# A change to a kernel

A Trainium2 kernel in raw Bass. Each change is traced through the code before it is run; then its result is given, and at the end why.

## The inputs

From the reference program:

~~~python
D_MODEL = 1024
BATCH = 1
SEQ = 512
DEPTH = 1
DEC_BATCH = 8
DEC_SEQ = 16
PAST_LEN = 512
CHUNK = 64
D_CONV = 1024
CONV_W = 3
N_RET_HEADS = 4
RET_DK = 256
RET_DV = 512
D_RET_QK = N_RET_HEADS * RET_DK
D_RET_V = N_RET_HEADS * RET_DV
D_FF = 2816
ROPE_BASE = 10000.0
LN_EPS = 1e-5
GN_EPS = 1e-6
ALPHA = (2 * DEPTH) ** 0.25
BETA = (8 * DEPTH) ** -0.25
SPLITS = (D_CONV, D_CONV, D_CONV, D_RET_QK, D_RET_QK, D_RET_V, D_RET_V, D_MODEL, D_MODEL)
D_IN = sum(SPLITS)
kernel_name = "hybrid_shortconv_retention_macaron_deepnorm_step"
_drawn_inputs = setup_inputs
def setup_inputs(seed: int = 0) -> dict:
    key = jax.random.key(seed)
    ks = jax.random.split(key, 24)
    f32 = jnp.float32
    def nrm(k, shape, scale):
        return jax.random.normal(k, shape, f32) * scale
    def gain(k):
        return 1.0 + nrm(k, (DEPTH, D_MODEL), 0.02)
    def bias(k):
        return nrm(k, (DEPTH, D_MODEL), 0.02)
    col_scale = jnp.concatenate([
        jnp.full((n,), BETA if i in (2, 5) else 1.0, f32) for i, n in enumerate(SPLITS)])
    return {
        "x_prompt": nrm(ks[0], (BATCH, SEQ, D_MODEL), 1.0),
        "x_sample": nrm(ks[1], (DEC_BATCH, DEC_SEQ, D_MODEL), 1.0),
        "cache_conv": nrm(ks[2], (DEPTH, DEC_BATCH, CONV_W - 1, D_CONV), 1.0),
        "state_ret": nrm(ks[3], (DEPTH, DEC_BATCH, N_RET_HEADS, RET_DK, RET_DV), 1.0),
        "ln1_g": gain(ks[4]),
        "ln1_b": bias(ks[5]),
        "ffn1_w_up": nrm(ks[6], (DEPTH, D_MODEL, 2 * D_FF), D_MODEL ** -0.5),
        "ffn1_w_down": nrm(ks[7], (DEPTH, D_FF, D_MODEL), BETA * D_FF ** -0.5),
        "w_in": nrm(ks[8], (DEPTH, D_MODEL, D_IN), D_MODEL ** -0.5) * col_scale,
        "conv_w": nrm(ks[9], (DEPTH, CONV_W, D_CONV), CONV_W ** -0.5),
        "w_conv_br": nrm(ks[10], (DEPTH, D_CONV, D_MODEL), BETA * D_CONV ** -0.5),
        "w_ret_br": nrm(ks[11], (DEPTH, D_RET_V, D_MODEL), BETA * D_RET_V ** -0.5),
        "w_out": nrm(ks[12], (DEPTH, D_MODEL, D_MODEL), BETA * D_MODEL ** -0.5),
        "ln2_g": gain(ks[13]),
        "ln2_b": bias(ks[14]),
        "ffn2_w_up": nrm(ks[15], (DEPTH, D_MODEL, 2 * D_FF), D_MODEL ** -0.5),
        "ffn2_w_down": nrm(ks[16], (DEPTH, D_FF, D_MODEL), BETA * D_FF ** -0.5),
        "ln3_g": gain(ks[17]),
        "ln3_b": bias(ks[18]),
    }
def setup_inputs(seed=0):
    import zlib
    import numpy as np
    out = dict(_drawn_inputs(seed))
    spreads = {}
    factors = {'ln2_g': 2.717, 'ln2_b': 2.836, 'ln3_g': 2.875, 'ln3_b': 2.903}
    for name, (base, spread) in spreads.items():
        noise = np.random.default_rng([zlib.crc32(name.encode()), seed]).standard_normal(out[name].shape)
        drawn = base * np.exp(spread * noise) if base else spread * noise
        out[name] = __import__('jax').numpy.asarray(drawn.astype(out[name].dtype))
    for name, factor in factors.items():
        out[name] = (out[name] * factor).astype(out[name].dtype)
    return out
~~~

## The kernel

This version passes the check below. Parts that the changes do not touch are left out, as marked.

~~~python
from contextlib import ExitStack
import concourse.bass as bass
import numpy as np
from concourse import mybir
D = 1024
NP, NS_, TS = 512, 8, 16
NT = NP + NS_ * TS
TT = NT // 128
PT = NP // 128
HALF = NT // 2
KT = D // 128
D_FF = 2816
# ... lines 13 to 15 left out
H, DK, DV = 4, 256, 512
# ... lines 17 to 20 left out
EARLY = 3
FIRST_UNITS = 4
FIRST_HI = 4
# ... lines 24 to 26 left out
LEAD = 1
# ... lines 28 to 33 left out
SWISH_TILES = 3
# ... lines 35 to 50 left out
def slots():
# ... lines 52 to 74 left out
QUAD_COUNT = (QUADS, len(PROJECTIONS), QUADS)
QUAD_START = (0, QUADS, QUADS + len(PROJECTIONS))
QUAD_GROUP = (4, len(PROJECTIONS), 4)
# ... lines 78 to 97 left out
    return PROJECTIONS[q][0] in ("q", "k") or is_gate(q) or is_swish(q)
def spills(q, parity):
    return sum(is_spilled(p) for p in range(parity, q, 2))
# ... lines 101 to 106 stand in the diff
        self.at = at
    def __call__(self, more=0):
        return self.at + more
    def past(self, n):
        return self.at >= n
    def add(self, k=1):
        self.at += k
A11, S12, A12, S3, A22, S4 = range(6)
SLOT = {A11: 0, S12: 1, A12: 3, S3: 4, A22: 5, S4: 6}
def operand_order(stage):
    order = [(0, what) for what in range(6)]
    quads, group = QUAD_COUNT[stage], QUAD_GROUP[stage]
    for q in range(quads):
        starts, ends = q % group == 0, q % group == group - 1
# ... lines 121 to 129 left out
PLACE = [{item: n for n, item in enumerate(operand_order(stage))} for stage in range(3)]
P1, P6, P7, P4 = range(4)
def chain_order(stage):
    order = []
    quads, group = QUAD_COUNT[stage], QUAD_GROUP[stage]
# ... lines 135 to 174 left out
def build_layer(nc, a):
    f32, f32r = mybir.dt.float32, mybir.dt.float32r
    ALU, ACT = mybir.AluOpType, mybir.ActivationFunctionType
    ctx = ExitStack()
    with ctx:
        def sb(name, shape, dt=f32):
            return ctx.enter_context(nc.sbuf_tensor(name, shape, dt))
        def sem(name):
            return ctx.enter_context(nc.semaphore(name))
        z = sb("z", [128, TT, D])
        xh_at = (nc.sbuf_base + 31) // 32 * 32
        xh = sb("xh", [128, KT, NT], f32r)
        xl_at = (nc.sbuf_base + 31) // 32 * 32
        xl = sb("xl", [128, KT, NT], f32r)
        assert xl_at == xh_at + 4 * KT * NT
        raw_at = (nc.sbuf_base + 31) // 32 * 32
        raw = sb("raw", [128, NSPL, D])
        wl = nc.alloc_sbuf_tensor_at("wl", [128, NSPL, D], f32r, offset=raw_at)
        wh = sb("wh", [128, NSPL, D], f32r)
        ident = sb("ident", [128, 128])
        mv = sb("mv", [128, TT + 1, 2])
        stats = sb("stats", [128, TT + 1, 12])
# ... lines 197 to 203 stand in the diff
        swish_sig = yr[:, 6:8, :]
        slab = (nc.sbuf_base + 31) // 32 * 32
        end = nc.sbuf_base + nc.sbuf_bytes_remaining
        class Region:
            def __init__(self, at=slab):
                self.at = at
            def take(self, name, shape, dt=f32):
                at = self.at
                self.at += -(-4 * int(np.prod(shape[1:])) // 32) * 32
                assert self.at <= end, (name, self.at, end)
                return nc.alloc_sbuf_tensor_at(name, shape, dt, offset=at)
# ... lines 215 to 220 left out
        sig, h32 = fz.take("sig", [128, NT]), fz.take("h32", [128, NT])
# ... lines 222 to 224 left out
        sums_at = fm.at
# ... lines 226 to 230 left out
        hh = fm.take("hh", [128, max(GROUPS), NT], f32r)
        hl = fm.take("hl", [128, max(GROUPS), NT], f32r)
        xin = Region(h_at).take("xin", [128, KT, NT])
        ct = [nc.alloc_sbuf_tensor_at(f"ct{n}", [128, 4, NT], f32, offset=at + 4 * HALF)
              for n, at in enumerate((xh_at, xl_at))]
# ... lines 236 to 242 left out
        hm = Region()
        cos, sin = hm.take("cos", [128, NT]), hm.take("sin", [128, NT])
        ht = hm.take("ht", [128, HT_W])
        state = hm.take("state", [128, 4, 2 * DV])
        og_at = hm.at
        qh, ql = hm.take("qh", [128, 2, NT], f32r), hm.take("ql", [128, 2, NT], f32r)
        kh, kl = hm.take("kh", [128, 2, NT], f32r), hm.take("kl", [128, 2, NT], f32r)
        om = Region(og_at)
        ogh, ogl = om.take("ogh", [128, 4, NT], f32r), om.take("ogl", [128, 4, NT], f32r)
        qx = hm.take("qx", [128, 2, 144])
        gate_r = Region(xh_at).take("gate_r", [128, KT, NT])
        mix = Region(xl_at).take("mix", [128, KT, NT])
        vh_at = hm.at
        vh, vl = hm.take("vh", [128, PT, DV], f32r), hm.take("vl", [128, PT, DV], f32r)
        vs = hm.take("vs", [128, DV])
        kd, on5 = Region(hm.at).take("kd", [128, TT, DK]), hm.take("on5", [128, DV])
# ... lines 259 to 266 stand in the diff
        rot = Region(rot_at).take("rot", [128, 2, NT])
        on = Region(hm.at).take("on", [128, 5, DV])
        qkr = Region(hm.at)
        q_raw, k_raw = qkr.take("q_raw", [128, 2, NT]), qkr.take("k_raw", [128, 2, NT])
        hm.level_with(vh_at)
        sch, scl = hm.take("sch", [128, 1280], f32r), hm.take("scl", [128, 1280], f32r)
        rope = Region(hm.at).take("rope", [128, 2, NT])
        sk = Region(og_at)
        k4 = [sk.take(n, [128, DK], f32r) for n in ("k4h", "k4l")]
        sv = Region(hm.at + 2 * 4 * NT)
        v4 = [sv.take(n, [128, DV], f32r) for n in ("v4h", "v4l")]
        sg = hm.take("sg", [128, 4, NT])
        z_kept = Region(sums_at).take("z_kept", [128, TT, D])
        y = Region(sums_at).take("y", [128, TT, D])
        squares = t32[:, :, 0:D]
        cm = Region(sums_at)
        zh, zl = cm.take("zh", [128, KT, NT], f32r), cm.take("zl", [128, KT, NT], f32r)
        xt = Region(sums_at + 4 * 16 * HALF)
# ... lines 285 to 287 left out
        for n, (raw_at, hi_at) in enumerate(((t_at[1], t_at[2]), (t_at[0], t_at[3]))):
# ... lines 289 to 297 left out
        ps = ctx.enter_context(nc.psum_tensor("ps", [128, 8, 512], f32))
# ... lines 299 to 311 left out
        psum_full, psum_free = sem("psum_full"), sem("psum_free")
        x_in = [sem(f"x_in{n}") for n in range(len(X_PIECES))]
        consts_in, z_in, ln_in, table_in, rope_in, cache_in = (
            sem(n) for n in ("consts_in", "z_in", "ln_in", "table_in", "rope_in", "cache_in"))
# ... lines 316 to 323 left out
        dve_step = sem("dve_step")
# ... lines 325 to 328 left out
        z_kept_in = [sem(f"z_kept_in{t}") for t in range(TT)]
        x_high, x_low, x_kept = sem("x_high"), sem("x_low"), sem("x_kept")
# ... lines 331 to 338 stand in the diff
        state_in = [sem(f"state_in{i}") for i in range(4)]
        state_out = [sem(f"state_out{i}") for i in range(4)]
# ... lines 341 to 345 left out
        def cols(k, w, of):
            return of[:, k * w:(k + 1) * w]
# ... lines 348 to 352 left out
        def quad_slot(of, what):
            at = SLOT[what]
            return of[:, at:at + 2, :] if what == S12 else of[:, at, :]
# ... lines 356 to 363 left out
        def dram_state(t, group, slot, i):
            return a[t][4 * group + slot, bass.ds(i, 1)].rearrange("o (k p) e -> p (o k) e", p=128)
# ... lines 366 to 371 left out
        def gated_parts(n):
            dp, pt = (n // 2, n % 2) if n < 4 else (n - 4, None)
            dvs = slice(2 * dp, 2 * dp + 2)
            if n < 4:
                def part(t):
# ... lines 377 to 383 left out
        U_O1, U_SP, U_T5, U_S1A, U_OUT, U_S1B, U_S0 = 25, 26, 28, 30, 34, 38, 54
        assert U_S0 == U_S1B + 4 + 2 * KT - 4
        assert U_S0 + 8 == HEAD_BANKS
        def slot_free(engine, c):
            if c == FIRST_IN_DEAD[0]:
                engine.wait_ge(chain_full, chained(QUADS - 1, P7))
            elif c in FIRST_IN_DEAD:
                engine.wait_ge(psum_full, HEADS_BANKS + H * HEAD_BANKS)
# ... lines 392 to 394 left out
        def _(sync):
            ck, qk = Count(), Count()
# ... lines 397 to 403 left out
            def load_quad(stage):
# ... lines 405 to 407 left out
                for part, what in ((0, S3), (1, A22)):
# ... lines 409 to 411 left out
                    sync.dma_start(qraw[:, slot, :], a["quads"][2 * n + part]).then_inc(quad_loaded[slot], 16)
# ... lines 413 to 481 left out
            def head_loads(i):
                load(HEAD_CHUNKS - 2)
                sync.wait_ge(psum_full, HEADS_BANKS + i * HEAD_BANKS + U_O0 + 1)
# ... lines 485 to 492 stand in the diff
                head_loads(i)
                load(2)
# ... lines 495 to 497 left out
            sync.wait_ge(psum_full, HEADS_BANKS + (H - 1) * HEAD_BANKS + U_T)
            for n in range(KT // 2):
                ms = slice(2 * n, 2 * n + 2)
                sync.dma_start(gate_r[:, ms, :], a["gate_r"][:, ms, :]).then_inc(gate_r_in[n], 16)
                sync.dma_start(mix[:, ms, :], a["mix"][:, ms, :]).then_inc(mix_in[n], 16)
# ... lines 503 to 516 left out
            assert (ck.at, qk.at) == (CHUNKS, sum(QUAD_COUNT))
        @block.gpsimd
        def _(pool):
            ck, hk, qk = Count(FIRST_HI), Count(FIRST_HI), Count()
# ... lines 521 to 592 left out
            def projections():
                high(ck(4))
# ... lines 595 to 602 left out
                for _ in range(3):
                    sums(1)
                    low()
                for _ in range(len(PROJECTIONS) - 5):
# ... lines 607 to 609 left out
            for _ in range(KT - 1 + H * HEAD_CHUNKS + KT - 1):
                high(ck(2))
# ... lines 612 to 615 left out
            pool.wait_ge(y_biased, 16)
            for t in range(ADDED):
                pool.wait_ge(y_scaled, t + 1)
# ... lines 619 to 625 stand in the diff
                if owed[0]:
                    owed[0] = False
                    ins.then_inc(chunk_used, 1)
                return ins
            def mm3(out, lhs, rhs, start, stop, adds=False):
                mm(out, lhs[1], rhs[0], start, False, adds)
                mm(out, lhs[0], rhs[1], False, False, adds)
                return mm(out, lhs[0], rhs[0], False, stop, adds)
            def bank(n=1):
                b = bk.at % 8
                if bk.past(8):
                    pe.wait_ge(psum_free, bk(n - 8))
                bk.add(n)
                return b
            def chunk():
                s = slot_of(ck.at)
                ck.add()
                if ck() > FIRST_HI:
                    pe.wait_ge(chunk_split, ck(-FIRST_HI))
                elif ck() > 1:
                    pe.wait_ge(first_low, ck(1))
                return s
            def idle_products(n, b):
                for _ in range(n):
                    mm(ps[:, b, 0:HALF], ones[:, 0:128], ones[:, :], True, True)
            def unit(w_of, x_hi, x_lo, kts, x_wait=None):
                b = bank(2)
                for half in range(2):
                    c = slice(half * HALF, (half + 1) * HALF)
                    for k in range(kts):
                        if x_wait:
                            x_wait(half, k)
                        last = mm3(ps[:, (b + half) % 8, 0:HALF], w_of(k), (x_hi[:, k, c], x_lo[:, k, c]),
                                   k == 0, k == kts - 1)
                    last.then_inc(psum_full, 1)
            def by_halves(own, w_ofs, x, kts, before_half, chunk_each=False, before_unit=None,
                          before_k=None):
                for half in range(2):
                    before_half(half)
                    c = slice(half * HALF, (half + 1) * HALF)
                    for u, w_of in enumerate(w_ofs):
                        if before_unit:
                            before_unit(half, u)
                        for k in range(kts):
                            if before_k:
                                before_k(half, u, k)
                            last = mm3(ps[:, (own + 2 * u) % 8 + half, 0:HALF], w_of(k),
                                       (x[0][:, k, c], x[1][:, k, c]), k == 0, k == kts - 1)
                        if half == 1:
                            last.then_inc(psum_full, 2)
# ... lines 676 to 680 left out
            def natural(n_chunks, l_hi, l_lo, before=None, led=None):
                b0 = bk.at - LEAD if led is not None else bk.at
                def product(s, k, t):
# ... lines 684 to 686 left out
                    last = mm3(ps[:, (b0 + t) % 8, :], (l_hi[:, k, tok], l_lo[:, k, tok]),
                               (cols(kk, 512, w_hi(s)), cols(kk, 512, w_lo(s))),
                               k == 0, k == 2 * n_chunks - 1)
                    if k == 2 * n_chunks - 1:
                        last.then_inc(psum_full, 1)
# ... lines 692 to 700 left out
            def out_products():
                b0 = bk.at
                done = {}
                def product(s, half, k, t):
                    at = last_bank(t, half)
                    n = done[t, half] = done.get((t, half), 0) + 1
                    if n == 1:
                        pe.wait_ge(psum_free, b0 + at - 7)
                    tok, kk = slice(t * 128, (t + 1) * 128), k % 2
                    last = mm3(ps[:, (b0 + at) % 8, :], (xh[:, k, tok], xl[:, k, tok]),
                               (cols(kk, 512, w_hi(s)), cols(kk, 512, w_lo(s))), n == 1, n == KT)
                    if n == KT:
                        last.then_inc(psum_full, 1)
# ... lines 714 to 722 left out
                parts = []
# ... lines 724 to 735 left out
            def last_down(led, h0, by_tile):
                b0 = bk.at - LEAD
                done = {(t, 0): 2 for t in range(LEAD)}
                def product(s, half, k, t):
                    at = last_bank(t, half)
                    n = done[t, half] = done.get((t, half), 0) + 1
                    if n == 1:
                        pe.wait_ge(psum_free, b0 + at - 7)
                    tok, kk = slice(t * 128, (t + 1) * 128), k % 2
                    last = mm3(ps[:, (b0 + at) % 8, :], (hh[:, k, tok], hl[:, k, tok]),
                               (cols(kk, 512, w_hi(s)), cols(kk, 512, w_lo(s))), n == 1, n == 4)
                    if n == 4:
                        last.then_inc(psum_full, 1)
# ... lines 749 to 752 left out
                parts = [] if by_tile else [(led, 0, 0)]
# ... lines 754 to 773 left out
            def first_down():
                slots, b0 = [], bk.at
                def product(n, t, k):
                    tok = slice(t * 128, (t + 1) * 128)
                    last = mm3(ps[:, (b0 + n * TT + t) % 8, :], (hh[:, k, tok], hl[:, k, tok]),
                               (cols(k, 512, w_hi(slots[n])), cols(k, 512, w_lo(slots[n]))), k == 0, k == 1)
                    if k == 1:
                        last.then_inc(psum_full, 1)
                wide = [(0, t) for t in range(TT)] + [(1, t) for t in range(8 - TT)]
                for k in range(2):
                    pe.wait_ge(h_ready, hr(k + 1))
# ... lines 785 to 797 left out
            def lead_down():
                pe.wait_ge(h_ready, hr(2))
# ... lines 800 to 806 left out
            def product(bank_at, slot, x, start):
                for k in range(4):
                    last = mm3(ps[:, bank_at, 0:HALF], (cols(k, 128, wqh[:, slot, :]), cols(k, 128, wql[:, slot, :])),
# ... lines 810 to 822 left out
            def quad(n):
# ... lines 824 to 854 left out
                product(w, SLOT[S4], b22, False).then_inc(psum_full, banks_of(n))
# ... lines 856 to 887 left out
            def to_T(pieces):
                for t, q in pieces:
                    b = bank()
                    if q == 0:
                        zr.add()
                        pe.wait_ge(z_ready, zr())
                    for k in range(4):
                        last = nc.tensor.transpose(cols(k, 128, ps[:, transposed_bank(b, t, q), :]),
                                                   cols(4 * q + k, 128, z[:, t, :]), ident[:, :])
                        if owed[0]:
                            owed[0] = False
                            last.then_inc(chunk_used, 1)
                    last.then_inc(psum_full, 1)
# ... lines 901 to 904 left out
            def first_units():
# ... lines 906 to 924 left out
                pe.wait_ge(hi_loaded[s0], 16 * high_loads_of_slot(ck.at))
# ... lines 926 to 950 left out
                pe.wait_ge(hi_loaded[s], 16 * high_loads_of_slot(ck.at))
# ... lines 952 to 959 left out
                for u in range(FIRST_UNITS):
                    pe.wait_ge(x_kept, kept + 2 * EARLY + u + 1)
                    for k in range(KT):
# ... lines 963 to 966 left out
                        last = products(u, 1, k, (0, 0), False, k == KT - 1)
                    last.then_inc(psum_full, 2)
                    owed[0] = True
            def transposed(srcs, done=True):
                b = bank()
                for k, src in enumerate(srcs):
                    last = nc.tensor.transpose(cols(k, 128, ps[:, b, :]), src, ident[:, :])
                    if owed[0]:
                        owed[0] = False
                        last.then_inc(chunk_used, 1)
                last.then_inc(psum_full, 1)
# ... lines 978 to 992 stand in the diff
                    pe.wait_ge(state_in[bb], i * 48 + 16 * (group + 1))
                for d in range(2):
                    for bb in range(4):
                        s = 16 * (4 * group + bb)
                        mm(ps[32 * bb:32 * bb + 32, b, :], qx[:, d, s:s + 32], cols(d, DV, state[:, bb, :]),
                           d == 0, False)
                if group == 0:
                    pe.wait_ge(psum_free, bk(U_O0 - (U_O0 + 1)))
                for bb in range(4):
                    s = SC0[4] + 16 * (4 * group + bb)
                    last = mm(ps[32 * bb:32 * bb + 32, b, :], sc[:, s:s + 32], vs[:, :], False, True)
                last.then_inc(psum_full, 1)
            def head(i):
                u0 = bk.at
# ... lines 1007 to 1010 left out
                for j in range(TT):
                    if j != 4:
                        b = bank()
                    at, q0, n = (0, j * 128, NP - j * 128) if j < 3 else ((j - 3) * 256, (j - 1) * 128, 256)
                    kt = slice(j * 128, (j + 1) * 128)
                    for d in range(2):
                        last = mm3(ps[:, b, at:at + n], (kh[:, d, kt], kl[:, d, kt]),
                                   (qh[:, d, q0:q0 + n], ql[:, d, q0:q0 + n]), d == 0, d == 1)
                    if j != 3:
                        last.then_inc(psum_full, 1)
                assert bk.at - u0 == U_O0
                cross(0, i)
                head_wait()
                for t in range(PT):
                    b = bank()
                    for j in range(t + 1):
                        c = SC0[j] + (t - j) * 128
                        last = mm3(ps[:, b, :], (sch[:, c:c + 128], scl[:, c:c + 128]),
                                   (vh[:, j, :], vl[:, j, :]), j == 0, j == t)
                    last.then_inc(psum_full, 1)
                assert bk.at - u0 == U_G
                unit_of_chunk()
                assert bk.at - u0 == U_T
                pe.wait_ge(psum_free, u0 + U_G)
# ... lines 1035 to 1038 left out
                assert bk.at - u0 == U_SP
                for d in range(2):
                    b = bank()
                    c = slice(d * 128, (d + 1) * 128)
                    for j in range(PT):
                        last = mm3(ps[:, b, :], (knh[:, j, c], knl[:, j, c]), (vh[:, j, :], vl[:, j, :]),
                                   j == 0, j == PT - 1)
                    last.then_inc(psum_full, 1)
                assert bk.at - u0 == U_T5
                pe.wait_ge(psum_free, u0 + U_O1 + 1)
# ... lines 1049 to 1055 stand in the diff
                    w_ofs = [lambda k, u=u: (cols(2 * k + u, 128, w_hi(s)), cols(2 * k + u, 128, w_lo(s)))
                             for u in range(2)]
                    if m == 0:
                        bank(4)
                        by_halves(bk.at - 4, w_ofs, (ogh, ogl), 4, lambda half: head_wait())
                    else:
                        for w_of in w_ofs:
# ... lines 1063 to 1070 stand in the diff
                for q in range(len(PROJECTIONS)):
                    quad(PROJ + q)
                unit_of_chunk()
                unit_of_chunk(zh, zl, lambda half, k: pe.wait_ge(conv_ready, k + 1))
# ... lines 1075 to 1081 stand in the diff
            for i in range(H):
                head(i)
            out_products()
            begin_stage()
            ffn(False)
            assert ck.at == CHUNKS
        @block.scalar
        def _(act):
            bk, root, ad, sn, hi, kept = (Count() for _ in range(6))
# ... lines 1091 to 1094 left out
            def copy(out, in_, **kw):
                return nc.scalar.activation(out, in_, ACT.Copy, **kw)
            def full(n=1):
                b = bk.at % 8
                bk.add(n)
                act.wait_ge(psum_full, bk())
# ... lines 1101 to 1104 left out
            def quad_hi_part(n, what):
# ... lines 1106 to 1114 left out
                copy(quad_slot(wqh, what), quad_source(n, what)).then_inc(quad_hi, 1)
            def chain_copy(n, product, out, **kw):
                act.wait_ge(chain_full, chained(n, product))
                copy(out, ps[:, roles[n][0], 0:HALF], **kw).then_inc(chain_copied, 1)
# ... lines 1119 to 1123 left out
            def x_hi_parts(stage):
                for j, t in enumerate(T_HIGH_ORDER):
                    act.wait_ge(t_summed, 4 * stage + j + 1)
                    copy(th[:, t, :], t32[:, t, :]).then_inc(t_hi, 1)
            def window(ffn):
# ... lines 1129 to 1149 left out
                    act.dma_start(z[:, PT, :], a["x_sample"]).then_inc(z_in, 16)
                plain_hi(2 * ffn + 1)
# ... lines 1152 to 1158 stand in the diff
                if stage_of(n) == 1:
                    if is_gate(local(n)):
# ... lines 1161 to 1176 left out
                else:
                    at = 2 * (m // 2 % 2)
                    act.wait_ge(h_summed, m // 2 + 1)
                    copy(by_tile(hh[:, at:at + 2, :]), c).then_inc(h_hi, 1)
# ... lines 1181 to 1230 left out
            def high_part(t, q, b):
                part = slice(4 * q, 4 * q + 4), slice(t * 128, (t + 1) * 128)
                copy(xh[:, part[0], part[1]], four(ps[:, b, :])).then_inc(x_high, 1)
            def natural_part(t, q, b):
                part = slice(4 * q, 4 * q + 4), slice(t * 128, (t + 1) * 128)
                kept.add()
                act.wait_ge(x_low, kept())
                copy(xin[:, part[0], part[1]], four(ps[:, b, :])).then_inc(x_kept, 1)
            def to_T(pieces):
                early = pieces is EARLY_PIECES
                at = bk.at
                banks = {piece: transposed_bank((at + n) % 8, *piece) for n, piece in enumerate(pieces)}
                for n, piece in enumerate(HIGH_ORDER if early else pieces):
                    act.wait_ge(psum_full, at + pieces.index(piece) + 1)
# ... lines 1245 to 1250 left out
            for n in range(1, len(X_PIECES), 2):
                half, ks = X_PIECES[n]
                c, f = slice(half * HALF, (half + 1) * HALF), slice(ks[0], ks[-1] + 1)
                act.dma_start(xin[:, f, c], a["x_T"][:, f, c]).then_inc(x_in[n], 16)
            def first_hi_part(c, part=slice(0, D)):
                act.wait_ge(raw_loaded[c % NSPL], 16 * (c // NSPL + 1))
                copy(wh[:, c % NSPL, part], raw[:, c % NSPL, part]).then_inc(first_hi, 1)
            for n, (half, ks) in enumerate(X_PIECES):
                c, f = slice(half * HALF, (half + 1) * HALF), slice(ks[0], ks[-1] + 1)
                act.wait_ge(x_in[n], 16)
                result(copy(xh[:, f, c], xin[:, f, c]))
                if n == 0:
                    first_hi_part(0, slice(0, D // 2))
                    first_hi_part(0, slice(D // 2, D))
# ... lines 1265 to 1267 left out
            for what in (A11, S12, A12, S3, A22, S4):
                quad_hi_part(PROJ, what)
# ... lines 1270 to 1276 stand in the diff
                                  dram_state("state_ret", 0, slot, i)).then_inc(state_in[slot], 16)
            def table_load(i):
                act.dma_start(ht[:, :], one(a["tables"][bass.ds(i, 1)].rearrange("o p k -> p o k"))
                              ).then_inc(table_in, 16)
            def qk_load(i):
                for n, raw_tile in enumerate((q_raw, k_raw)):
# ... lines 1283 to 1286 left out
            def projections():
# ... lines 1288 to 1293 left out
                for k in range(KT):
                    act.wait_ge(conv_made, k // 2 + 1)
                    copy(zh[:, k, :], yr[:, k, :]).then_inc(conv_hi, 1)
                for m in range(2):
                    unit_gate(tiles_of(ccbuf)[:, m, :])
                for m in range(0, KT, 2):
                    bk.add(4)
                    act.wait_ge(psum_free, bk())
                    act.dma_start(a["mix"][:, m:m + 2, :], yr[:, m:m + 2, :]).then_inc(mix_saved, 16)
# ... lines 1303 to 1311 left out
                        act.dma_start(a["conv_state"], cout[:, :, :, :]).then_inc(conv_out, 16)
            def merge_hi(ms):
# ... lines 1314 to 1328 stand in the diff
                    act.dma_start(dram_state("ret_sample", group, slot, i),
                                  state[:, slot, :].rearrange("p (k e) -> p k e", k=2)
                                  ).then_inc(state_out[slot], 16)
            def head(i):
                u0 = bk.at
# ... lines 1334 to 1343 left out
                for t in range(TT):
                    b = full()
                    result(copy(vh[:, t, :] if t < PT else v4[0][:, :], ps[:, b, :]))
                result(copy(vs[:, :], ps[:, b, :]))
                act.wait_ge(table_in, i * 16 + 16)
                if i:
                    act.wait_ge(sp_out, i * 16)
                for t in range(TT):
# ... lines 1352 to 1370 stand in the diff
                    act.wait_ge(psum_free, bk(1))
# ... lines 1372 to 1382 stand in the diff
                state_store(i, 1, (0, 1), u0 + U_S1A)
                act.wait_ge(psum_free, u0 + U_T5)
                act.dma_start(a["ret_prompt"][bass.ds(i, 1)].rearrange("o (k p) e -> p (o k) e", p=128),
# ... lines 1386 to 1393 stand in the diff
                state_load(i)
                if i == H - 1:
                    merge_hi(range(4))
                state_store(i, 0, range(4), u0 + U_S0)
                bk.add(u0 + HEAD_BANKS - bk.at)
# ... lines 1399 to 1410 left out
            def chunk_hi_part(c):
                r = slot_of(c)
                act.wait_ge(raw_loaded[r], 16 * loads_of_slot(c))
                copy(w_hi(r), w_raw(r)).then_inc(hi_made, 1)
            chunk_hi_part(BY_ACT[0])
            chunk_hi_part(BY_ACT[1])
            act.wait_ge(psum_full, bk(EARLY))
# ... lines 1418 to 1429 left out
            def scale(t):
                nc.scalar.activation(y[:, t, :], y[:, t, :], ACT.Copy, scale=rt[:, 2, t:t + 1]).then_inc(y_scaled, 1)
# ... lines 1432 to 1450 left out
        def _(dve):
            bk, ad, st, hr, zr, root, lo, xc = (Count() for _ in range(8))
            V = nc.vector
            def step(ins):
                st.add()
                ins.then_inc(dve_step, 1)
            def after():
                dve.wait_ge(dve_step, st())
            def full(n=1):
                b = bk.at % 8
                bk.add(n)
                dve.wait_ge(psum_full, bk())
# ... lines 1463 to 1542 left out
            def conv_sample(j):
                def seqs(v, m):
                    return tile(v, m)[:, NP:NT].rearrange("p (s r) -> p s r", s=NS_)
                parts = [(seqs(ccbuf, m), seqs(cy, m), cache[:, 2 * j + m, :, :], 2 * j + m) for m in range(2)]
# ... lines 1547 to 1583 left out
            def quad(n):
# ... lines 1585 to 1587 left out
                _, y, w = bank_roles(bk.at % 8)
# ... lines 1589 to 1799 left out
            def last_norm(scale):
                early, b0 = range(EARLY), bk.at
# ... lines 1802 to 1849 left out
            def to_T(pieces):
                early = pieces is EARLY_PIECES
                at = bk.at
                for t, q in LOW_ORDER if early else pieces:
# ... lines 1854 to 1856 left out
                    dve.wait_ge(psum_full, at + n + 1)
                    dve.wait_ge(x_high, highs(xc(), (t, q)))
                    part = slice(4 * q, 4 * q + 4), slice(t * 128, (t + 1) * 128)
                    tt(xl[:, part[0], part[1]], ps[:, b, :].rearrange("p (a b) -> p a b", a=4),
                       xh[:, part[0], part[1]].bitcast(f32), ALU.subtract).then_inc(x_low, 1)
# ... lines 1862 to 1864 left out
            def first_low_part(c, made, part=slice(0, D)):
                dve.wait_ge(first_hi, made)
                tt(wl[:, c % NSPL, part], raw[:, c % NSPL, part], wh[:, c % NSPL, part].bitcast(f32),
                   ALU.subtract).then_inc(first_low, 1)
            V.memset(ones[:, :].bitcast(f32), 1.0).then_inc(ones_made, 1)
            for n, (half, ks) in enumerate(X_PIECES):
                c, f = slice(half * HALF, (half + 1) * HALF), slice(ks[0], ks[-1] + 1)
                act_result()
                tt(xl[:, f, c], xin[:, f, c], xh[:, f, c].bitcast(f32), ALU.subtract).then_inc(x_ready, 1)
                if n == 0:
                    first_low_part(0, 1, slice(0, D // 2))
                    first_low_part(0, 2, slice(D // 2, D))
            first_low_part(1, 3)
            first_low_part(2, 4)
# ... lines 1879 to 1886 stand in the diff
            def signal_head():
                after()
                V.memset(rt[:, 3, 5:6], 0.0).then_inc(head_ready, 1)
            def gated(n):
                b = full()
                _, _, tmp, silu = gated_parts(n)
# ... lines 1893 to 1895 left out
                else:
                    tt(tmp.rearrange("p k (s r) -> p k s r", s=NS_),
                       ps[:, b, :].rearrange("p (k s r) -> p k s r", k=2, s=NS_)[:, :, :, 0:TS],
                       silu.rearrange("p k (s r) -> p k s r", s=NS_), ALU.mult).then_inc(psum_free, 1)
            def gated_lo(n):
                act_result()
                hi, lo, tmp, _ = gated_parts(n)
                step(tt(lo, tmp, hi.bitcast(f32), ALU.subtract))
            def head(i):
                u0 = bk.at
# ... lines 1906 to 1909 left out
                for t in range(TT):
                    b = full()
                    act_result(1 if t < PT else 2)
                    hi, lo = (vh[:, t, :], vl[:, t, :]) if t < PT else (v4[0][:, :], v4[1][:, :])
# ... lines 1914 to 1937 left out
                for t in (PT, *range(PT)):
                    hi, lo = (knh[:, t, :], knl[:, t, :]) if t < PT else (k4[0][:, :], k4[1][:, :])
                    last = split(hi, lo, kd[:, t, :])
                    if t == PT:
                        last.then_inc(k4_made, 1)
# ... lines 1943 to 1960 left out
                dve.wait_ge(swish_in, 16 * (i + 1))
# ... lines 1962 to 2009 left out
                def merge(m):
# ... lines 2011 to 2016 left out
                    tt(yr[:, m, :], yr[:, m, :], mix[:, m, :], ALU.add).then_inc(merged_sum, 1)
# ... lines 2018 to 2053 left out
def decay_tables():
# ... lines 2055 to 2058 left out
    scale = f(DK ** -0.5)
# ... lines 2060 to 2097 left out
def weight_chunks(ffn1_up, ffn1_down, w_in, w_conv, w_ret, w_out, ffn2_up, ffn2_down):
# ... lines 2099 to 2126 left out
    for h in range(H):
        natural(w_in, IN_AT["v"] + h * DV, 0, KT)
        t_unit(w_in, IN_AT["g"] + h * DV + SWISH_TILES * 128)
        for m in range(4):
            out.append(tiled(w_ret[h * DV:(h + 1) * DV, m * 256:(m + 1) * 256], 256))
# ... lines 2132 to 2134 left out
    return np.stack(out)
def kernel(x_prompt, x_sample, cache_conv, state_ret, ln1_g, ln1_b, ffn1_w_up, ffn1_w_down, w_in, conv_w,
# ... lines 2137 to 2139 left out
    def arr(v):
        return np.ascontiguousarray(np.asarray(v))
    xp, xs = arr(x_prompt)[0], arr(x_sample).reshape(NS_ * TS, D)
    x = np.concatenate([xp, xs])
    cos, sin = rope_tables()
    ins = {
        "x_T": x.T.reshape(KT, 128, NT).transpose(1, 0, 2),
# ... lines 2147 to 2149 left out
        "cache": arr(cache_conv)[0].reshape(NS_, 2, KT, 128).transpose(3, 2, 0, 1),
# ... lines 2151 to 2153 left out
        "quads": quad_chunks(*(arr(w)[0] for w in (ffn1_w_up, w_in, ffn2_w_up))),
        "ln1_g": arr(ln1_g), "ln1_b": arr(ln1_b), "ln2_g": arr(ln2_g), "ln2_b": arr(ln2_b),
# ... lines 2156 to 2163 stand in the diff
        "ret_prompt": (H, DK, DV), "ret_sample": (NS_, H, DK, DV),
    }
    ins = {k: np.ascontiguousarray(v) for k, v in ins.items()}
    nc = bacc.Bacc("TRN2", target_bir_lowering=False, num_devices=1)
    ins = {f"in_{k}": v for k, v in ins.items()}
    args = {k[3:]: nc.dram_tensor(k, v.shape, mybir.dt.float32, kind="ExternalInput").ap() for k, v in ins.items()}
# ... lines 2170 to 2176 stand in the diff
    r = {k: r[f"out_{k}"] for k in outs}
    conv = r["conv_state"].transpose(2, 3, 1, 0).reshape(NS_ + 1, 2, D)
    return (r["y_prompt"][None], r["y_sample"].reshape(NS_, TS, D), conv[None, 0:1], r["ret_prompt"][None, None],
            conv[None, 1:], r["ret_sample"][None])
~~~

## The check

Each version is built for the chip and then run in the instruction-level simulator with its race detector on. The run must end, and the outputs must be finite and agree with the reference within bounds. A version can fail by a data race, a semaphore race, a deadlock, NaN or inf, wrong values, a read of memory that it has not written, or a refusal by the build. The simulator fills memory that was never written with NaN and refuses most reads of bytes that still belong to an earlier tile.

## Change 1, to the kernel above

~~~diff
--- before.py
+++ after.py
@@ -101,6 +101,7 @@
 def gates_made(q):
     return 4 + sum(is_gate(p) for p in range(q + 1))
 GATES = gates_made(len(PROJECTIONS) - 1) + 2
+PACKED, PACK_STORES, PACK_LOADS = 3 * TS, 16 * 3, 16 * 2
 HT_S, HT_M, HT_Q, HT_K, HT_G, HT_W = 0, 512, 640, 768, 773, 776
 class Count:
     def __init__(self, at=0):
@@ -197,7 +198,6 @@
         rt = sb("rt", [128, 4, TT + 1])
         convw = sb("convw", [128, 3, KT])
         ones = sb("ones", [128, HALF], f32r)
-        odd_even = sb("odd_even", [128, 2])
         cache = sb("cache", [128, KT, NS_, 2])
         cout = sb("cout", [128, KT, NS_ + 1, 2])
         yr = z[:, :, :].rearrange("p a b -> p (a b)").rearrange("p (a b) -> p a b", a=KT)
@@ -259,8 +259,8 @@
         sp = hm.take("sp", [128, 2, DV])
         knh, knl = hm.take("knh", [128, PT, DK], f32r), hm.take("knl", [128, PT, DK], f32r)
         vp, kp = hm.take("vp", [128, 4, DV], f32r), hm.take("kp", [128, 4, DK], f32r)
-        km = hm.take("km", [128, 4, DK], f32r)
         SC0 = [0, 512, 896, 1152, 1280]
+        hm.at = max(hm.at, sums_at + 8 * KT * NT)
         rot_at = hm.at
         ogt = Region(hm.at).take("ogt", [128, 1280])
         sc = hm.take("sc", [128, 1424])
@@ -331,8 +331,8 @@
         z_ready = sem("z_ready")
         root_asked = sem("root_asked")
         head_ready = sem("head_ready")
-        packed = sem("packed")
-        keys_masked = sem("keys_masked")
+        values_saved, keys_saved = sem("values_saved"), sem("keys_saved")
+        values_packed, keys_packed = sem("values_packed"), sem("keys_packed")
         swish_sig_made, swish_made, swish_in, k4_made = (
             sem(n) for n in ("swish_sig_made", "swish_made", "swish_in", "k4_made"))
         conv_ready = sem("conv_ready")
@@ -485,8 +485,15 @@
                 for slot in range(4):
                     sync.dma_start(state[:, slot, :].rearrange("p (k e) -> p k e", k=2),
                                    dram_state("state_ret", 1, slot, i)).then_inc(state_in[slot], 16)
-                sync.wait_ge(packed, i * 24 + 12)
-                sync.dma_start(sg[:, 0:SWISH_TILES, :], a["swish"][i]).then_inc(swish_in, 16)
+                for out, of, saved, done in ((vp, "packed_values", values_saved, values_packed),
+                                             (kp, "packed_keys", keys_saved, keys_packed)):
+                    sync.wait_ge(saved, PACK_STORES * (i + 1))
+                    for odd in range(2):
+                        sync.dma_start(out[64 * odd:64 * odd + PACKED, :, :].bitcast(f32),
+                                       a[of].rearrange("(g o) p d -> o p g d", o=2)[odd]).then_inc(done, 16)
+                    if out is kp:
+                        continue
+                    sync.dma_start(sg[:, 0:SWISH_TILES, :], a["swish"][i]).then_inc(swish_in, 16)
             ffn(0)
             projections()
             for i in range(H - 1):
@@ -619,7 +626,7 @@
                 pool.dma_start(y_rows(t), y[:, t, :], accum_op=ALU.add).then_inc(y_added, 16)
         @block.tensor
         def _(pe):
-            ck, bk, hr, zr, hd, kc = (Count() for _ in range(6))
+            ck, bk, hr, zr, hd = (Count() for _ in range(5))
             owed = [False]
             def mm(out, lhs, rhs, start, stop, adds=False):
                 ins = nc.tensor.matmul(out, lhs, rhs, start=start, stop=stop, skip_group_check=adds)
@@ -978,15 +985,17 @@
             def head_wait():
                 hd.add()
                 pe.wait_ge(head_ready, hd())
-            def state_products(group, slots):
-                for bb in slots:
-                    kc.add()
-                    pe.wait_ge(keys_masked, kc())
-                    for d in range(2):
-                        b = bank()
-                        last = mm(ps[:, b, :], km[:, bb, d * 128:(d + 1) * 128],
-                                  vp[:, (4 * group + bb) // 2, :], True, True)
-                    last.then_inc(psum_full, 2)
+            def state_products(i, g):
+                b0 = bk.at
+                bank(4)
+                pe.wait_ge(values_packed, PACK_LOADS * (i + 1))
+                pe.wait_ge(keys_packed, PACK_LOADS * (i + 1))
+                for d in range(2):
+                    for odd in range(2):
+                        rows = slice(64 * odd, 64 * odd + PACKED)
+                        last = mm(ps[:, (b0 + 2 * odd + d) % 8, :], kp[rows, g, d * 128:(d + 1) * 128],
+                                  vp[rows, g, :], True, True)
+                last.then_inc(psum_full, 4)
             def cross(group, i):
                 b = bank()
                 for bb in range(4):
@@ -1049,7 +1058,7 @@
                 for dp in range(2):
                     transposed([cols(2 * dp + k, 128, o) for k in range(2) for o in (on[:, 0, :], on5[:, :])])
                 assert bk.at - u0 == U_S1A
-                state_products(1, (0, 1))
+                state_products(i, 2)
                 assert bk.at - u0 == U_OUT
                 for m in range(4):
                     s = chunk()
@@ -1063,8 +1072,9 @@
                             unit(w_of, ogh, ogl, 4)
                     owed[0] = True
                     if m == 0:
-                        state_products(1, (2, 3))
-                state_products(0, range(4))
+                        state_products(i, 3)
+                for g in range(2):
+                    state_products(i, g)
             def projections():
                 first_units()
                 assert bk.at == PROJ_BANKS
@@ -1075,7 +1085,7 @@
                 for _ in range(KT - 1):
                     unit_of_chunk(zh, zl)
             ffn(True)
-            pe.wait_ge(consts_in, 32)
+            pe.wait_ge(consts_in, 16)
             begin_stage()
             projections()
             assert bk.at == HEADS_BANKS
@@ -1152,7 +1162,6 @@
                 bk.add(2 + 2 * TT)
                 if ffn == 0:
                     act.dma_start(ident[:, :], a["ident"]).then_inc(consts_in, 16)
-                    act.dma_start(odd_even[:, :], a["odd_even"]).then_inc(consts_in, 16)
                     act.dma_start(convw[:, :, :], a["conv_w"]).then_inc(cache_in, 16)
                     act.dma_start(cache[:, :, :, :], a["cache"]).then_inc(cache_in, 16)
             def gate(n):
@@ -1270,7 +1279,6 @@
             act.wait_ge(chunk_split, FFN_CHUNKS - FIRST_HI)
             ln_load(1)
             roots_and_to_T(1)
-            act.wait_ge(consts_in, 32)
             def state_load(i):
                 for slot in range(4):
                     act.dma_start(state[:, slot, :].rearrange("p (k e) -> p k e", k=2),
@@ -1314,15 +1322,9 @@
                 for m in ms:
                     act.wait_ge(merged_sum, m + 1)
                     copy(xh[:, m, :], yr[:, m, :]).then_inc(merged_hi, 1)
-            def pack(out, n, part):
-                for g in range(4):
-                    copy(out[32 * n:32 * n + 32, g, :], part[32 * g:32 * g + 32, :].bitcast(f32)
-                         ).then_inc(packed, 1)
-            def masked_keys(group):
-                for bb in range(4):
-                    st = 4 * group + bb
-                    copy(km[:, bb, :], kp[:, st // 2, :].bitcast(f32),
-                         scale=odd_even[:, st % 2:st % 2 + 1]).then_inc(keys_masked, 1)
+            def save_packed(out, parts, saved):
+                for n, part in enumerate(parts):
+                    act.dma_start(out[:, TS * n:TS * n + TS, :], part[:, :].bitcast(f32)).then_inc(saved, 16)
             def state_store(i, group, slots, use):
                 for n, slot in enumerate(slots):
                     act.wait_ge(psum_free, bk(use + 2 * n + 2 - bk.at))
@@ -1352,19 +1354,19 @@
                     b = full()
                     result(copy(kd[:, t, :], ps[:, b, 0:DK], scale=ht[:, HT_K + t:HT_K + t + 1]))
                 act.wait_ge(psum_free, u0 + U_K)
-                pack(vp, 0, v4[0])
-                pack(vp, 1, v4[1])
-                pack(vp, 2, v4[0])
+                if i:
+                    act.wait_ge(values_packed, PACK_LOADS * i)
+                save_packed(a["packed_values"], (v4[0], v4[1], v4[0]), values_saved)
                 act.wait_ge(k4_made, i + 1)
-                pack(kp, 0, k4[0])
-                pack(kp, 1, k4[0])
-                pack(kp, 2, k4[1])
+                if i:
+                    act.wait_ge(keys_packed, PACK_LOADS * i)
+                save_packed(a["packed_keys"], (k4[0], k4[0], k4[1]), keys_saved)
                 roots(0, 5)
                 bk.add(U_G - U_SC)
                 def gate(half):
                     b = full()
                     result(nc.scalar.activation(cols(half, HALF, sg[:, SWISH_TILES, :]), ps[:, b, 0:HALF], ACT.Sigmoid))
-                act.wait_ge(packed, i * 24 + 12)
+                act.wait_ge(values_saved, PACK_STORES * (i + 1))
                 gate(0)
                 gate(1)
                 def gated_hi(n):
@@ -1372,11 +1374,10 @@
                     hi, _, tmp, _ = gated_parts(n)
                     result(copy(hi, tmp))
                     bk.add(1)
+                act.wait_ge(keys_saved, PACK_STORES * (i + 1))
                 for n in range(4):
                     gated_hi(n)
                 roots(5, 6)
-                act.wait_ge(packed, i * 24 + 24)
-                masked_keys(1)
                 bk.add(U_T5 - U_O1)
                 for n in range(4, 6):
                     gated_hi(n)
@@ -1386,8 +1387,6 @@
                               sp[:, :, :]).then_inc(sp_out, 16)
                 if i < H - 1:
                     qk_load(i + 1)
-                act.wait_ge(psum_full, u0 + U_S1B + 4)
-                masked_keys(0)
                 state_store(i, 1, (2, 3), u0 + U_S1B)
                 for slot in range(4):
                     act.wait_ge(state_out[slot], i * 32 + 16)
@@ -1879,8 +1878,6 @@
             ffn(0)
             end_stage(1, 0.5 / ALPHA)
             projections()
-            step(V.memset(vp[96:128, :, :].bitcast(f32), 0.0))
-            step(V.memset(kp[96:128, :, :].bitcast(f32), 0.0))
             def normalise(b, c, out):
                 V.tensor_scalar(out, ps[:, b, :], mv[:, c, 0:1], rt[:, 2, c:c + 1],
                                 ALU.subtract, ALU.mult).then_inc(psum_free, 1)
@@ -2156,8 +2153,6 @@
         "ln3_g": arr(ln3_g), "ln3_b": arr(ln3_b),
         "cos": cos, "sin": sin, "tables": decay_tables(),
         "ident": np.eye(128, dtype=np.float32),
-        "odd_even": ((np.arange(128)[:, None] // TS % 2 == np.arange(2)[None, :])
-                     & (np.arange(128)[:, None] < 96)).astype(np.float32),
     }
     outs = {
         "y_prompt": (NP, D), "y_sample": (NS_ * TS, D), "conv_state": (128, KT, NS_ + 1, 2),
@@ -2170,7 +2165,7 @@
     args |= {k: nc.dram_tensor(f"out_{k}", s, mybir.dt.float32, kind="ExternalOutput").ap() for k, s in outs.items()}
     args["z_scratch"] = nc.dram_tensor("z_scratch", (128, TT, D), mybir.dt.float32, kind="Internal").ap()
     for name, shape in (("qk", (H, 2, 128, 2, NT)), ("swish", (H, 128, SWISH_TILES, NT)), ("gate_c", (128, KT, NT)), ("gate_r", (128, KT, NT)),
-                        ("mix", (128, KT, NT))):
+                        ("mix", (128, KT, NT)), ("packed_values", (NS_, PACKED, DV)), ("packed_keys", (NS_, PACKED, DK))):
         args[name] = nc.dram_tensor(f"{name}_scratch", shape, mybir.dt.float32, kind="Internal").ap()
     build_layer(nc, args)
     r = run_bass_kernel_spmd(nc, [ins], core_ids=[0]).results[0]
~~~

### Trace

Step 1. The hunks in order.
- Constants: PACKED = 48, PACK_STORES = 48, PACK_LOADS = 32.
- SBUF: `odd_even` and `km` go. `hm.at = max(hm.at, sums_at + 8 * KT * NT)` is added before `rot_at`.
- Semaphores: `packed` and `keys_masked` go; `values_saved`, `keys_saved`, `values_packed` and `keys_packed` come.
- SP: loads of `vp` and `kp` from DRAM scratch, with the swish load between them.
- PE: `kc` goes; `state_products(i, g)` uses 48 rows from partition 0 or 64. Its calls change to g = 2, 3, 0, 1. `consts_in` is awaited at 16.
- ACT: one constant load and one wait go, `pack` becomes three DMA stores, `masked_keys` goes, and the waits are rewritten.
- DVE: two memsets go. Host: `odd_even` goes and two scratch tensors come.

Step 2. Constants. The only printed loads that increment `consts_in` were ident and odd_even, 16 each. One remains, so the total is 16 and the PE wait for 16 is met only by the full ident load. The ACT wait for 32 guarded the `odd_even` scale, which no printed line reads any more. Other users in left-out lines cannot be seen.

Step 3. Layout, in bytes from slab. cos and sin 5120, ht 3104, state 16384, so og_at = 24608. qh to kl take 20480, giving 45088. qx gives 46240, vh and vl 62624, vs 64672, on5 66720, sp 70816, knh and knl 79008, vp 87200, kp 91296. `km` took 4·256·4, that is 4096, to 95392. Could the downward shift put q_raw and k_raw, loaded early, over the still live zh/zl? Those two end at sums_at + 2·4·KT·NT = sums_at + 40960, and the `max` keeps everything from rot_at at or above that. The absolute total cannot be formed since the takes that set `sums_at` are unprinted; the region shrinks unless the max exceeds the old end.

Step 4. Values into scratch. Are v4[0] and v4[1] complete when the ACT queue issues the DMA? A DMA does not follow the ACT pipeline by itself. v4[0] is written by `result(copy(...))`. DVE runs `act_result(2)` at t = PT before its split, and ACT then does `act.wait_ge(psum_free, u0 + U_K)`. The DVE release for that tile is in left-out lines, but this is the wait that already guarded ACT's reading of DVE-written v4[1], and it carries v4[0] transitively. For keys, `k4_made` is incremented by the last op of the PT split, whose low part is derived from the high part.

Step 5. Store shapes. `out[:, TS*n:TS*n+TS, :]` is [8, 16, 512], and `part[:, :]` is [128, 512]. Both hold 65536 elements in the order sequence, row, column. The SBUF side steps partitions in dim 0 only, so the Trainium skill's rule about later dims stepping partitions is kept. Does the builder accept unequal ranks? Elsewhere the code matches dims by rearrange (state, sp). No printed line settles it, so this stays a risk. Element order is right: partition p = 16s + r lands in [s, 16n + r].

Step 6. Loads. `"(g o) p d -> o p g d"` at [odd] gives [48, 4, d], equal to `out[64*odd:64*odd+48, :, :]`. Sequence 2g + odd lands in group g on rows 64·odd. Rows are v: high, low, high and k: high, high, low, so the product is kh·vh + kh·vl + kl·vh, the old set. The destinations 0:48 and 64:112 are all PE reads, so the removed memsets of 96:128 leave nothing unwritten among the rows read. The DVE's `step` counts itself, so its numbers stay consistent.

Step 7. Semaphore values. Head 0: three stores bring values_saved to 48; SP waits 48; two loads bring values_packed to 32; PE waits 32. Head 1: ACT waits values_packed ≥ 32 before storing, closing the scratch overwrite; then 96 and 64. Head 3: 192 and 128. Keys are the same. Can increments of two heads mix? ACT waits `values_saved` ≥ 48(i+1) before gate(0) and `keys_saved` before gated_hi, so a head's stores finish before the next head's. Each wait names a full multiple, and all scratch transfers wait for DMA completion.

Step 8. Reuse of the sources. v4 occupies bytes 5120 to 9216 from the sg base; tile 3 of sg starts at 7680 and tiles 0 to 2 end there. SP loads the swish tiles only after `values_saved`, and ACT writes tile 3 only after its own such wait. k4 lies at og_at under ogh; gated_hi writes it only after `keys_saved`. All are covered.

Step 9. Reuse of vp and kp. Can SP overwrite them while PE still reads for head i-1? `head_loads(i)` first waits `psum_full ≥ HEADS_BANKS + i*HEAD_BANKS + U_O0 + 1`, which lies past the last +4 of head i-1. The same wait covers head 0 against the PE's reads of zh/zl.

Step 10. PE banks. bank(4) waits psum_free to bk - 4 before advancing, thus all four earlier users. Writes go to b0, b0+2, b0+1, b0+3: the Trainium skill warns that different row tiles must not access one bank at once, and within one call here row tiles 0 and 64 never share one. The old order was 2·bb + d; the new 2·odd + d is the same. Since matmuls complete in program order, one +4 on the last is sound. Counts: 30+4 = 34, 38+4 = 42, 54+8 = 62, agreeing with the asserts. 48 rows from 0 or 64 fit a row tile, and both operands start alike. With `owed`, the first mm takes chunk_used and the fourth takes psum_full.

Step 11. Deadlock. SP now blocks on keys_saved before its following `load(2)`. Key storing needs ACT past kd and DVE's k4_made, both before DVE's swish_in wait; the swish load is issued before SP's keys wait. HEAD_CHUNKS - 2 chunks are already issued. ACT's wait on keys_packed for i-1 was served by SP's previous trip. No cycle shows. The call for head H-1 is in left-out lines.

Step 12. Removed waits. `psum_full ≥ U_S1B + 4` preceded masked_keys(0); the following state_store waits psum_free for the same banks, which is stronger. `packed` ≥ 24 guarded masked_keys(1) and the later masked_keys(0). `keys_masked` is replaced by both packed waits on PE.

Step 13. Weighing. The riskiest new access is the SP load over vp/kp, closed by the `U_O0 + 1` wait in head_loads. The remaining doubt is builder acceptance of the [8, 16, d] against [128, d] store. The forecast is a pass.

Verdict before the run: it passes the check (chance of passing: 80 in 100).

### Result

The version passed the check.

## Why change 1 passed

A near version failed with a data race:

~~~text
RaceCondition: Single-core race (core 0)
WRITE(rot_96) without proper synchronization with prior op READ(zl_111) which is PE instruction #5799, but this WRITE is only synchronized with PE instructions through #5776.
Prior Instruction I-8292 :  PE Matmult out=[dt.float32@ps_set:[[4096, 128], [1, 320]]] in=[dt.float32r@zl_111_set+4480:[[5120, 128], [1, 320]], dt.float32r@wh_set+2944:[[3072, 128], [1, 128]]] start_tensor_calc=False stop_tensor_calc=False tile_size=(128, 128) tile_position=(0, 0) 
[cut]
~~~

From that version to this one:

~~~diff
--- before.py
+++ after.py
@@ -261,4 +261,5 @@
         vp, kp = hm.take("vp", [128, 4, DV], f32r), hm.take("kp", [128, 4, DK], f32r)
         SC0 = [0, 512, 896, 1152, 1280]
+        hm.at = max(hm.at, sums_at + 8 * KT * NT)
         rot_at = hm.at
         ogt = Region(hm.at).take("ogt", [128, 1280])
~~~

The most fragile place is the address of everything taken from `rot_at` upward. Removing `km = hm.take("km", [128, 4, DK], f32r)` lowers that address by 4·256·4 = 4096 bytes per partition, from 95392 to 91296 above the slab. The space is shared with `zh` and `zl`, which start at `sums_at` and end at `sums_at + 8 * KT * NT`, 40960 bytes on. PE still reads them in the last projection units.

`hm.at = max(hm.at, sums_at + 8 * KT * NT)` keeps `rot_at` at or above that end. It is the only line by which the near version differs. Without it, the message reports a WRITE of `rot` not ordered after a PE READ of `zl` at +4480. Since 4480 = 7·640, that is the last k tile, and [1, 320] is its first half. The WRITE is ordered with PE only through #5776, not #5799.

In the kernel before the change, the 4096 bytes of `km` most likely held `rot` clear. The takes that set `sums_at` are not printed, so its exact value cannot be formed. The rule comes from the code's layout and the message: tensors overlaid on one address range, when one engine reads and another writes, need a wait between the last read and the next write, or separate bytes. Here the bytes are separate.

On a chip. No chip run of this version is shown, and a pass in the simulator leaves that open.

The trace in hindsight. The forecast was right. Step 3 decided it: it asked about the downward shift over live `zh`/`zl` and closed it with the `max` line. Its layout sums recount correctly, up to 91296 and 95392. It asked about `q_raw` and `k_raw`; the near run names `rot`, which sits lowest, while `q_raw` starts 5696 bytes higher, after `sc`. Step 13 ranked the `vp`/`kp` load as riskiest and left the shift out.



The result settles step 5's doubt: the builder accepts the [8, 16, d] store from [128, d]. Step 4 (the DVE release before `U_K`), step 11 (chunk loads and the last head's call) and step 2 (other `consts_in` users) rested partly on left-out lines.

To carry over. When a change removes a tensor from the middle of a bump-allocated overlay, recompute where each later tensor lands and check it against the end of every older tensor that another engine may still be reading. A removed buffer may have been the padding that kept the two apart.
